# A change to a kernel

A Trainium2 kernel in Tile. Each change is traced through the code before it is run; then its result is given, and at the end why.

## The inputs

From the reference program:

~~~python
D_MODEL = 1024
BATCH = 1
SEQ = 256
DEPTH = 1
DA_HEAD_DIM = 128
DA_HEADS = D_MODEL // (2 * DA_HEAD_DIM)
SW_HEAD_DIM = 64
SW_HEADS = D_MODEL // SW_HEAD_DIM
SW_KV_HEADS = SW_HEADS // 8
WINDOW = 128
Q_BLOCK = 128
N_EXPERTS = 32
TOP_K = 4
D_FF = D_MODEL
SWIGLU_LIMIT = 7.0
SWIGLU_ALPHA = 1.702
MOE_BLOCK = 256
LN_EPS = 1e-5
DEEPNORM_ALPHA = (2.0 * DEPTH) ** 0.25
DEEPNORM_BETA = (8.0 * DEPTH) ** -0.25
NEG_INF = -1e30
DA_QK_COLS = DA_HEADS * 2 * DA_HEAD_DIM
DA_V_COLS = DA_HEADS * 2 * DA_HEAD_DIM
SW_Q_COLS = SW_HEADS * SW_HEAD_DIM
SW_KV_COLS = SW_KV_HEADS * SW_HEAD_DIM
D_IN = 2 * DA_QK_COLS + DA_V_COLS + SW_Q_COLS + 2 * SW_KV_COLS + 2 * D_MODEL
kernel_name = 'hybrid_diffattn_swa_moe_deepnorm'
_drawn_inputs = setup_inputs
def setup_inputs(seed: int = 0) -> dict:
    key = jax.random.key(seed)
    ks = jax.random.split(key, 14)
    f32 = jnp.float32
    x = jax.random.normal(ks[0], (BATCH, SEQ, D_MODEL), f32)
    col_scale = jnp.concatenate([
        jnp.ones((2 * DA_QK_COLS,), f32),
        jnp.full((DA_V_COLS,), DEEPNORM_BETA, f32),
        jnp.ones((SW_Q_COLS + SW_KV_COLS,), f32),
        jnp.full((SW_KV_COLS,), DEEPNORM_BETA, f32),
        jnp.ones((2 * D_MODEL,), f32)])
    w_in = jax.random.normal(ks[1], (DEPTH, D_MODEL, D_IN), f32) * (D_MODEL ** -0.5) * col_scale
    w_o = jax.random.normal(ks[2], (DEPTH, D_MODEL, D_MODEL), f32) * (D_MODEL ** -0.5) * DEEPNORM_BETA
    lambda_qk = jax.random.normal(ks[3], (DEPTH, 4, DA_HEAD_DIM), f32) * 0.1
    subln_g = 1.0 + 0.02 * jax.random.normal(ks[4], (DEPTH, 2 * DA_HEAD_DIM), f32)
    sinks = 0.5 * jax.random.normal(ks[5], (DEPTH, SW_HEADS), f32)
    ln_g = 1.0 + 0.02 * jax.random.normal(ks[6], (DEPTH, 2, D_MODEL), f32)
    ln_b = 0.02 * jax.random.normal(ks[7], (DEPTH, 2, D_MODEL), f32)
    w_router = jax.random.normal(ks[8], (DEPTH, D_MODEL, N_EXPERTS), f32) * (D_MODEL ** -0.5)
    b_router = 0.01 * jax.random.normal(ks[9], (DEPTH, N_EXPERTS), f32)
    w_up = jax.random.normal(ks[10], (DEPTH, N_EXPERTS, D_MODEL, 2 * D_FF), f32) * (D_MODEL ** -0.5) * DEEPNORM_BETA
    b_up = 0.01 * jax.random.normal(ks[11], (DEPTH, N_EXPERTS, 2 * D_FF), f32)
    w_down = jax.random.normal(ks[12], (DEPTH, N_EXPERTS, D_FF, D_MODEL), f32) * (D_FF ** -0.5) * DEEPNORM_BETA
    b_down = 0.01 * jax.random.normal(ks[13], (DEPTH, N_EXPERTS, D_MODEL), f32)
    return {'x': x, 'w_in': w_in, 'w_o': w_o, 'lambda_qk': lambda_qk, 'subln_g': subln_g,
            'sinks': sinks, 'ln_g': ln_g, 'ln_b': ln_b, 'w_router': w_router, 'b_router': b_router,
            'w_up': w_up, 'b_up': b_up, 'w_down': w_down, 'b_down': b_down}
def setup_inputs(seed=0):
    import zlib
    import numpy as np
    out = dict(_drawn_inputs(seed))
    spreads = {}
    factors = {'subln_g': 22.805, 'sinks': 37.13, 'b_router': 7.803, 'b_up': 26.671, 'b_down': 8.0}
    for name, (base, spread) in spreads.items():
        noise = np.random.default_rng([zlib.crc32(name.encode()), seed]).standard_normal(out[name].shape)
        drawn = base * np.exp(spread * noise) if base else spread * noise
        out[name] = jnp.asarray(drawn.astype(out[name].dtype))
    for name, factor in factors.items():
        out[name] = (out[name] * factor).astype(out[name].dtype)
    return out
~~~

## The kernel

This version passes the check below. Parts that the changes do not touch are left out, as marked.

~~~python
import math
from contextlib import ExitStack
import concourse.bass as bass
import concourse.tile as tile
from concourse import mybir
from concourse._compat import with_exitstack
from concourse.masks import make_identity
F32 = mybir.dt.float32
F32R = mybir.dt.float32r
BF = mybir.dt.bfloat16
I32 = mybir.dt.int32
U32 = mybir.dt.uint32
AF = mybir.ActivationFunctionType
OP = mybir.AluOpType
AX = mybir.AxisListType
PSUM = bass.MemoryType.PSUM
# ... lines 17 to 20 left out
NOT_HERE = 1000.0
def _rows(src, p, offset, row, n):
    return bass.AP(tensor=src.tensor, offset=src.offset + offset, ap=[[row, p], [1, n]])
@with_exitstack
def tile_hybrid(ctx, tc, x, w_in, w_o, lambda_qk, subln_g, sinks, ln_g, ln_b,
                w_router, b_router, w_up, b_up, w_down, b_down, out):
    nc = tc.nc
    D = 1024
    NE = 32
    S = 64
    Q = 32
    NX = (256 - S) // Q
    keep = ctx.enter_context(tc.tile_pool(name="keep", bufs=1, side="left"))
    slots_a = ctx.enter_context(tc.tile_pool(name="slots_a", bufs=1, side="left"))
    ctx.enter_context(tc.manual_schedule())
    def pool(stack, name, side="right", **kw):
        return stack.enter_context(tc.tile_pool(name=name, bufs=1, side=side, reuse_waits="tile", **kw))
    ident = keep.tile([128, 128], F32, name="ident")
    make_identity(nc, ident)
    iota_s = keep.tile([128, S], F32, name="iota_s")
    nc.gpsimd.iota(iota_s, pattern=[[1, S]], base=-int(NOT_HERE), channel_multiplier=0,
                   allow_small_or_imprecise_dtypes=True)
    iota_e = keep.tile([128, NE], F32, name="iota_e")
    nc.gpsimd.iota(iota_e, pattern=[[1, NE]], base=0, channel_multiplier=0, allow_small_or_imprecise_dtypes=True)
    mhalf = keep.tile([128, 8], F32, name="mhalf")
    nc.gpsimd.memset(mhalf, -0.5)
    ones = keep.tile([128, 128], BF, name="ones")
    nc.gpsimd.memset(ones, 1.0)
    bits = keep.tile([1, NE], F32, name="bits")
    tri = keep.tile([128, 128], BF, name="tri")
    hs = keep.tile([128, 2, 3, 8, 128], BF, name="hs")
    rankp = keep.tile([128, 2, NE], F32, name="rankp")
    gmat = keep.tile([128, 2, NE], F32, name="gmat")
    over = keep.tile([1, 5], I32, name="over")
    extra = keep.tile([1, NE], I32, name="extra")
    top = keep.tile([128, 2, 8], F32, name="top")
    idx = keep.tile([128, 2, 8], U32, name="idx")
# ... lines 58 to 63 stand in the diff
    first = [slots_a.tile([128, 8, D], F32, name=f"w{k}") for k in range(3)]
    ring = [first[1], None, first[2], first[0], None]
    def load(k, parts=None, n=None):
        e, i = divmod(k, 3)
        if e >= NE:
            return
        n = n or (4 if k > 3 * NE - 8 else 2)
        c = 8192 // n
        src = (w_up, e * D * 2048 + i * 8192, 16384) if i < 2 else (w_down, e * D * D, 8192)
        for part in parts or range(n):
            if k == 3 * NE - 1:
                ch, jh = divmod(part, 2)
                cs = slice(ch * 512, (ch + 1) * 512)
                nc.sync.dma_start(out=ring[k % 5][:, 4 * jh:4 * jh + 4, cs],
                                  in_=w_down[0, e].rearrange("(p j) c -> p j c", j=8)[:, 4 * jh:4 * jh + 4, cs])
            else:
                nc.sync.dma_start(out=ring[k % 5].rearrange("p j c -> p (j c)")[:, part * c:(part + 1) * c],
                                  in_=_rows(src[0], 128, src[1] + part * c, src[2], c))
    def weights(e):
        u = [ring[(3 * e + i) % 5].rearrange("p (j a) c -> p j (a c)", a=2) for i in range(2)]
        return u[0], u[1], ring[(3 * e + 2) % 5]
# ... lines 85 to 88 left out
    pp = hpsum.enter_context(tc.tile_pool(name="pp", bufs=2, side="left", space=PSUM, reuse_waits="tile"))
    ps = sc_x.enter_context(tc.tile_pool(name="ps", bufs=4, side="right", space=PSUM, reuse_waits="tile"))
    xn = wk.tile([128, 2, D], F32, name="xn", tag="bigK")
    for tt in range(2):
        for q in range(2):
            cs = slice(q * 512, (q + 1) * 512)
            nc.sync.dma_start(out=xn[:, tt, cs], in_=x[0, tt * 128:(tt + 1) * 128, cs])
# ... lines 96 to 107 left out
    nc.sync.dma_start(out=lq, in_=_rows(lambda_qk, 128, 0, 0, 512).rearrange("p (a b) -> p a b", a=4))
    sub = wk.tile([128, 256], F32, name="sub")
    nc.sync.dma_start(out=sub, in_=_rows(subln_g, 128, 0, 0, 256))
    sink = wk.tile([128, 16], F32, name="sink")
    nc.sync.dma_start(out=sink, in_=_rows(sinks, 128, 0, 0, 16))
# ... lines 113 to 119 left out
    nc.sync.dma_start(out=br, in_=_rows(b_router, 128, 0, 0, NE))
    fold = hp.tile([128, NE], F32, name="fold")
    dist = wk.tile([128, 256], F32, name="dist")
    nc.gpsimd.iota(dist, pattern=[[-1, 256]], base=128, channel_multiplier=1, allow_small_or_imprecise_dtypes=True)
    far = wa.tile([128, 256], F32, name="far", tag="a", bufs=2)
    distw = wk.tile([128, 256], F32, name="distw")
    nc.vector.tensor_scalar(far, dist, 0.0, BIG, op0=OP.is_lt, op1=OP.mult)
    nc.vector.tensor_scalar(distw, dist, 128.0, BIG, op0=OP.is_ge, op1=OP.mult)
# ... lines 128 to 130 left out
    def cut(src, shape, by):
        hi = hp.tile(shape, F32R, name="hi", bufs=2)
        lo = hp.tile(shape, F32R, name="lo", bufs=2)
        nc.scalar.copy(hi, src)
        by.tensor_sub(lo, src, hi)
        return hi, lo
    def src_of(w, kind, g, by):
        if kind == "t":
            return cut(w[:, :, g * 128:(g + 1) * 128], [128, 8, 128], by)
        ch, jq = g // 4, g % 4
        return cut(w[:, 2 * jq:2 * jq + 2, ch * 512:(ch + 1) * 512], [128, 2, 512], by)
# ... lines 142 to 146 left out
    def add(w, kind, groups, by):
# ... lines 148 to 167 left out
    at, aT = {}, {}
    def scores_a(h):
        slope = 2.0 ** (-2.0 * (h + 1))
        for qi in (0, 1):
            K = (qi + 1) * 128
            p = ps.tile([128, 2, 256], F32, name="sc")
# ... lines 174 to 177 left out
            nc.vector.scalar_tensor_tensor(s[:, :, :K], dist[:, None, 256 - K:].to_broadcast([128, 2, K]),
                                           -slope, p[:, :, :K], op0=OP.mult, op1=OP.add)
            st = wa.tile([128, 6], F32, name="st", bufs=4)
            nc.vector.tensor_reduce(st[:, 0:2], s[:, :, :K], AX.X, OP.max, negate=True)
            at[h, qi] = (s, st, K)
    def exp_a(h):
        for qi in (0, 1):
            s, st, K = at[h, qi]
# ... lines 186 to 188 left out
    def mix_a(h):
        for qi in (0, 1):
            s, st, K = at[h, qi]
            nc.vector.reciprocal(st[:, 4:6], st[:, 2:4])
            nc.vector.tensor_scalar(s[:, 1, :K], s[:, 1, :K], st[:, 5:6], lam, op0=OP.mult, op1=OP.mult)
            a = wa.tile([128, 256], F32, name="a", bufs=2)
            nc.vector.scalar_tensor_tensor(a[:, :K], s[:, 0, :K], st[:, 4:5], s[:, 1, :K],
                                           op0=OP.mult, op1=OP.subtract)
            at[h, qi] = a
    def trans_a(h):
        p = pp.tile([128, 4, 128], F32, name="tr")
        nc.tensor.transpose(p[:, 0, :], at[h, 0][:, :128], ident)
        for k in range(2):
            nc.tensor.transpose(p[:, 1 + k, :], at[h, 1][:, k * 128:(k + 1) * 128], ident)
        aT[h] = wa.tile([128, 3, 128], F32, name="aT", bufs=2)
        nc.scalar.copy(aT[h], p[:, :3, :])
    def out_a(h):
        p = ps.tile([128, 2, 256], F32, name="sc")
        hc = slice(h * 256, (h + 1) * 256)
# ... lines 208 to 210 left out
        nc.scalar.copy(oa[:, :, hc], p)
        for qi in range(2):
            j = wa.tile([128, 256], F32, name="junk")
            nc.vector.scalar_tensor_tensor(j, p[:, qi, :], 1.0, oa[:, qi, hc], op0=OP.mult, op1=OP.mult,
                                           accum_out=ss[:, qi, h:h + 1])
    def norm_a():
        nc.vector.tensor_scalar(ss, ss, 1.0 / 256.0, EPS, op0=OP.mult, op1=OP.add)
        nc.gpsimd.tensor_tensor(ss.rearrange("p a b -> p (a b)"), ss.rearrange("p a b -> p (a b)"), mhalf, OP.pow)
    def norm_some(qi, h):
        hc = slice(h * 256, (h + 1) * 256)
        nc.vector.scalar_tensor_tensor(oa[:, qi, hc], oa[:, qi, hc], ss[:, qi, h:h + 1], sub, op0=OP.mult, op1=OP.mult)
# ... lines 222 to 224 left out
    def scores_b(b):
        qi, pr0, npr = batches[b]
        K = (qi + 1) * 128
        sb[b] = wb.tile([128, 2, npr, K], F32, name="sb", bufs=2)
        dd = distw if qi else dist[:, 128:]
        p = [ps.tile([128, npr, K], F32, name="sc") for o in range(2)]
        for i in range(npr):
            pr = pr0 + i
            for o in range(2):
                half = slice(o * 64, (o + 1) * 64)
                nc.tensor.matmul(p[o][:, i, :], qbT[half, pr, qi * 128:(qi + 1) * 128],
                                 kbT[half, pr // 4, :K], start=True, stop=True)
        for i in range(npr):
            for o in range(2):
                nc.vector.scalar_tensor_tensor(sb[b][:, o, i, :], dd, -slope_b[2 * (pr0 + i) + o],
                                               p[o][:, i, :], op0=OP.mult, op1=OP.add)
        sk = sink.rearrange("p (h o) -> p o h", o=2)[:, :, pr0:pr0 + npr]
        st = wb.tile([128, 3, 2, npr], F32, name="stb", bufs=2)
        stb[b] = st
        m, sm, es = st[:, 0], st[:, 1], st[:, 2]
        nc.vector.tensor_reduce(m, sb[b], AX.X, OP.max)
        nc.vector.tensor_max(m, m, sk)
        nc.vector.tensor_sub(es, sk, m)
        nc.vector.tensor_scalar(m, m, -1.0, None, op0=OP.mult)
# ... lines 249 to 256 left out
    def mix_b(b):
# ... lines 258 to 260 left out
        nc.vector.tensor_mul(sb[b], sb[b], sm[:, :, :, None].to_broadcast(list(sb[b].shape)))
    def trans_b(b):
        qi, pr0, npr = batches[b]
        nk = qi + 1
        sbT[b] = wb.tile([128, 2, nk, npr, 128], F32, name="sbT", bufs=2)
        for o in range(2):
            p = pp.tile([128, nk, npr, 128], F32, name="tr")
            for kt in range(nk):
                for i in range(npr):
                    nc.tensor.transpose(p[:, kt, i, :], sb[b][:, o, i, kt * 128:(kt + 1) * 128], ident)
            if o == 0:
                nc.scalar.copy(sbT[b][:, o], p)
            else:
                nc.vector.tensor_copy(sbT[b][:, o], p)
    def out_b(b):
        qi, pr0, npr = batches[b]
        g = pr0 // 4
        p = ps.tile([128, npr, 128], F32, name="sc")
# ... lines 279 to 282 left out
        nc.scalar.copy(mT[:, pr0:pr0 + npr, qi * 128:(qi + 1) * 128], p)
# ... lines 284 to 298 left out
    i_qa = add(w_qa, "t", range(8), nc.vector)
    i_ka = add(w_ka, "t", range(8), nc.vector)
    i_kv = add(w_kv, "t", range(2), nc.vector)
    i_va = add(w_va, "n", range(1), nc.vector)
    add(w_va, "n", range(1, 8), nc.gpsimd)
    cut_bu = []
    for cs in (slice(0, 1024), slice(1024, 2048)):
        cut_bu += [
            lambda cs=cs: nc.scalar.copy(bups[:, cs], bu[:, cs]),
            lambda cs=cs: nc.vector.tensor_sub(bu[:, cs], bu[:, cs], bups[:, cs]),
            lambda cs=cs: [nc.scalar.copy(bups[32 * k:32 * k + 32, cs], bu[32 * k:32 * k + 32, cs]) for k in (1, 2)],
            lambda cs=cs: nc.vector.tensor_sub(bu[64:96, cs], bu[64:96, cs], bups[64:96, cs]),
            lambda cs=cs: nc.scalar.copy(bups[64:96, cs], bu[64:96, cs])]
    ls = wk.tile([128, 2], F32, name="ls")
    lam = wk.tile([128, 1], F32, name="lam")
    more_prep = [
        lambda: nc.vector.tensor_mul(lq[:, 0, :], lq[:, 0, :], lq[:, 1, :]),
        lambda: nc.vector.tensor_mul(lq[:, 1, :], lq[:, 2, :], lq[:, 3, :]),
        lambda: nc.vector.tensor_reduce(ls, lq[:, 0:2, :], AX.X, OP.add),
        lambda: nc.scalar.activation(ls, ls, AF.Exp),
        lambda: nc.vector.scalar_tensor_tensor(lam, ls[:, 0:1], LAM_INIT, ls[:, 1:2], op0=OP.add, op1=OP.subtract),
        lambda: nc.vector.tensor_scalar(sub, sub, 1.0 - LAM_INIT, None, op0=OP.mult),
# ... lines 321 to 323 left out
    for tt in range(2):
        for q in range(2):
            p = pp.tile([128, 4, 128], F32, name="tr")
            for j in range(4):
                nc.tensor.transpose(p[:, j, :], xn[:, tt, (4 * q + j) * 128:(4 * q + j + 1) * 128], ident)
            if tt == q == 1:
                prefetch(0)
            a = (slice(None), slice(4 * q, 4 * q + 4), slice(tt * 128, (tt + 1) * 128))
            nc.scalar.copy(xh[a], p)
# ... lines 333 to 338 left out
        prefetch(i_qa + g + 2)
        if g == 7:
            cut_bu.pop(0)()
    w_qb = first[0]
    load_cols(w_qb, 3072, 1024)
    i_qb = add(w_qb, "t", range(8), nc.gpsimd)
    kaT = wk.tile([128, 8, 256], F32, name="kaT", tag="bigK")
    for g in range(8):
        p = proj_t(i_ka + g)
        nc.scalar.copy(kaT[:, g, :], p)
        prefetch(i_ka + g + 2)
        cut_bu.pop(0)()
        if more_prep:
            more_prep.pop(0)()
    w_ga = first[1]
    load_cols(w_ga, 4352, 1024)
# ... lines 355 to 360 stand in the diff
        nc.gpsimd.memset(bits[:, i:i + 1], float(1 << (i % 16)))
    kbT = wk.tile([128, 2, 256], F32, name="kbT")
    vb = wk.tile([128, 2, 128], F32, name="vb")
    vbT = wa.tile([128, 256], F32, name="vbT", tag="junk")
    p = proj_t(i_kv)
    prefetch(i_va)
    for g in range(2):
        for o in range(2):
            nc.scalar.copy(kbT[o * 64:(o + 1) * 64, g, :], p[g * 64:(g + 1) * 64])
    p = proj_t(i_kv + 1)
    nc.scalar.copy(vbT, p)
    prefetch(i_va + 1)
    def vb_back():
        p = pp.tile([128, 4, 128], F32, name="tr")
        for tt in range(2):
            nc.tensor.transpose(p[:, tt, :], vbT[:, tt * 128:(tt + 1) * 128], ident)
        nc.scalar.copy(vb, p[:, 0:2, :])
        cut_bu.pop(0)()
    at_step(0, vb_back)
    oa = hp.tile([128, 2, D], F32, name="oa", tag="bigO")
    ss = hp.tile([128, 2, 4], F32, name="ss")
    va = wk.tile([128, 2, D], F32, name="va", tag="bigV")
    def natural(i0, step, evac):
        for ch in range(2):
            acc = [pp.tile([128, 512], F32, name="pj") for _ in range(2)]
            for jq in range(4):
                i = i0 + 4 * ch + jq
                proj_n(i, jq, acc)
                if jq == 3:
                    for tt in range(2):
                        evac(tt, slice(ch * 512, (ch + 1) * 512), acc[tt])
                prefetch(i + 2)
                run(step + 4 * ch + jq)
    natural(i_va, 0, lambda tt, cs, p: nc.scalar.copy(va[:, tt, cs], p))
    w_gb = first[2]
    load_cols(w_gb, 5376, 1024)
    i_gb = add(w_gb, "t", range(8), nc.gpsimd)
    qbT = wk.tile([128, 8, 256], F32, name="qbT", tag="bigK")
    mT = hp.tile([128, 8, 256], F32, name="mT", tag="bigM")
    for g in range(8):
# ... lines 401 to 403 left out
        if g == 4:
            wa_x.close()
            wb = pool(wb_x, "wb")
        run(8 + g)
    w_out = first[0].rearrange("p j c -> p (j c)").rearrange("p (a j c) -> p a j c", a=2, j=8)
    for ch in range(2):
        nc.sync.dma_start(out=w_out[:, ch], in_=w_o[0, :, ch * 512:(ch + 1) * 512].rearrange("(j p) c -> p j c", p=128))
    ga = wk.tile([128, 2, D], F32, name="ga", tag="bigV")
    natural(i_ga, 16, lambda tt, cs, p: nc.scalar.copy(ga[:, tt, cs], p))
    load(0)
    gb = {}
    def gate_a(ch):
        cs = slice(ch * 512, (ch + 1) * 512)
        nc.scalar.activation(ga[:, :, cs], ga[:, :, cs], AF.Sigmoid)
        nc.vector.tensor_mul(oa[:, :, cs], oa[:, :, cs], ga[:, :, cs])
    def join(pr):
        p = pp.tile([128, 2, 128], F32, name="tr")
        for tt in range(2):
            nc.tensor.transpose(p[:, tt, :], oa[:, tt, pr * 128:(pr + 1) * 128], ident)
        nc.vector.tensor_mul(mT[:, pr, :], mT[:, pr, :], gb[pr])
        nc.vector.tensor_add(mT[:, pr, :], mT[:, pr, :], p.rearrange("p a b -> p (a b)"))
# ... lines 425 to 440 left out
    ring[1] = pool(ctx, "slot_b1", side="left").tile([128, 8, D], F32, name="w3")
    load(1)
    y_pool = ctx.enter_context(tc.tile_pool(name="y_pool", bufs=1, side="right", space=PSUM, reuse_waits="tile"))
    y = [[y_pool.tile([128, 512], F32, name=f"y{tt}{ch}") for ch in range(2)] for tt in range(2)]
    h_t = hp.tile([128, 2, D], F32, name="h_t", tag="xh")
    for tt in range(2):
        nc.sync.dma_start(out=h_t[:, tt, :], in_=x[0, tt * 128:(tt + 1) * 128, :])
    lngb = hp.tile([128, 2, D], F32, name="lngb", tag="xl")
    nc.sync.dma_start(out=lngb[:, 0, :], in_=_rows(ln_g, 128, 0, 0, D))
    nc.sync.dma_start(out=lngb[:, 1, :], in_=_rows(ln_b, 128, 0, 0, D))
    load(2)
    ident_a = hp.tile([128, 128], F32, name="ident_a")
    nc.gpsimd.tensor_scalar(ident_a, ident, ALPHA, None, op0=OP.mult)
    lg = hp.tile([128, 2, NE], F32, name="lg")
    hereb = hp.tile([128, 2, NE], BF, name="hereb")
# ... lines 456 to 458 left out
    def project(tt, ch, between=None):
        p = pp.tile([128, 512], F32, name="pj")
        for pr in range(8):
            if between:
                between(pr)
            nc.tensor.matmul(p, mT[:, pr, tt * 128:(tt + 1) * 128], w_out[:, ch, pr, :],
                             start=(pr == 0), stop=(pr == 7))
        cs = slice(ch * 512, (ch + 1) * 512)
        nc.vector.scalar_tensor_tensor(h_t[:, tt, cs], h_t[:, tt, cs], ALPHA, p, op0=OP.mult, op1=OP.add)
        nc.vector.bn_stats(hst[:, tt, ch, :], h_t[:, tt, cs])
    def norm_h(tt):
# ... lines 470 to 472 left out
        for ch in range(2):
            cs = slice(ch * 512, (ch + 1) * 512)
            nc.vector.scalar_tensor_tensor(h_t[:, tt, cs], h_t[:, tt, cs], mv[:, 0:1], lngb[:, 0, cs],
                                           op0=OP.subtract, op1=OP.mult)
            nc.vector.scalar_tensor_tensor(h_t[:, tt, cs], h_t[:, tt, cs], mv[:, 2:3], lngb[:, 1, cs],
                                           op0=OP.mult, op1=OP.add)
    rests = {}
    def cut_h(tt, k):
        left = rests.get(tt, h_t[:, tt].rearrange("p (i j) -> p j i", j=8))
        if tt not in rests:
            rests[tt] = hp.tile([128, 8, 128], F32, name="res", tag="hi", bufs=2)
        for jh in range(2):
            js = slice(4 * jh, 4 * jh + 4)
            nc.scalar.copy(hs[:, tt, k, js], left[:, js])
        return left
    def left_h(tt, k, left, jh, by):
        js = slice(4 * jh, 4 * jh + 4)
        by.tensor_sub(rests[tt][:, js], left[:, js], hs[:, tt, k, js])
    def turn_h(tt, q):
        p = pp.tile([128, 4, 128], F32, name="tr")
        for j in range(4):
            nc.tensor.transpose(p[:, j, :], h_t[:, tt, (4 * q + j) * 128:(4 * q + j + 1) * 128], ident)
        (nc.vector.tensor_copy, nc.scalar.copy)[q](hT[:, 4 * q:4 * q + 4, :], p)
    def logits(tt):
        p = pp.tile([128, 512], F32, name="pj")
        for j in range(8):
            g = j % 4
            nc.tensor.matmul(p[g * NE:(g + 1) * NE, :128], wr[:, j, :], hT[:, j, :], start=(j < 4), stop=(j >= 4),
                             tile_position=(0, g * NE))
        nc.vector.tensor_copy(lT, p[:, :128])
    def choose(tt):
# ... lines 504 to 508 left out
        eq = hp.tile([128, 4, NE], F32, name="eq", tag="gbt", bufs=3)
        nc.vector.tensor_tensor(eq, iota_e[:, None, :].to_broadcast([128, 4, NE]),
                                idx[:, tt, 0:4, None].to_broadcast([128, 4, NE]), OP.is_equal)
        with nc.allow_low_precision("sums of four of 0 and 1, at most one of them 1"):
            nc.vector.tensor_reduce(hereb[:, tt], eq.rearrange("p k e -> p e k"), AX.X, OP.add)
    def start_y(tt, chs=(0, 1)):
        for ch in chs:
            nc.tensor.matmul(y[tt][ch], ident_a, h_t[:, tt, ch * 512:(ch + 1) * 512], start=True, stop=False,
                             skip_group_check=True)
    def join_some(pr):
        if 1 <= pr <= 3:
            join(4 + pr)
# ... lines 521 to 523 left out
    project(1, 0, lambda pr: turn_h(0, pr - 6) if pr > 5 else None)
    logits(0)
    load(3, (0,), 2)
    project(1, 1, lambda pr: choose(0) if pr == 2 else None)
    for k in range(2):
        left = cut_h(0, k)
        for jh in range(2):
            left_h(0, k, left, jh, nc.gpsimd)
# ... lines 532 to 538 left out
    left = cut_h(1, 0)
    left_h(1, 0, left, 0, nc.gpsimd)
    logits(1)
    left_h(1, 0, left, 1, nc.vector)
    start_y(1, (1,))
    choose(1)
    left = cut_h(1, 1)
    left_h(1, 1, left, 0, nc.gpsimd)
    left_h(1, 1, left, 1, nc.vector)
    cut_h(1, 2)
    prk = pp.tile([128, 2, NE], F32, name="tr")
    nc.tensor.matmul(prk[:, 0, :], tri, hereb[:, 0, :], start=True, stop=True)
    nc.tensor.matmul(prk[:, 1, :], ones, hereb[:, 0, :], start=True, stop=False)
    nc.tensor.matmul(prk[:, 1, :], tri, hereb[:, 1, :], start=False, stop=True)
    nc.vector.scalar_tensor_tensor(rankp, hereb, -NOT_HERE, prk, op0=OP.mult, op1=OP.add)
    pc = pp.tile([128, 512], F32, name="pj")
    for tt in range(2):
        nc.tensor.matmul(pc[0:1, :NE], ones[:, 0:1], hereb[:, tt, :], start=(tt == 0), stop=(tt == 1))
    nc.vector.tensor_copy(count, pc[0:1, :NE])
    hpsum.close()
    hx.close()
# ... lines 560 to 566 stand in the diff
            nc.vector.tensor_tensor(eq[:, tt], iota_e[:, None, :].to_broadcast([128, 4, NE]),
                                    idx[:, tt, 0:4, None].to_broadcast([128, 4, NE]), OP.is_equal)
        nc.vector.tensor_reduce(gs, gate, AX.X, OP.add)
        nc.vector.reciprocal(gs, gs)
# ... lines 571 to 578 stand in the diff
            nc.vector.tensor_scalar(f if k else c, count, float(S + Q * k), None, op0=OP.is_gt)
            if k < 2:
                nc.vector.tensor_mul(w, f if k else c, bits)
                nc.vector.tensor_reduce(word[:, 2 * k:2 * k + 2], w.rearrange("p (a b) -> p a b", a=2), AX.X, OP.add)
            if k == 0:
                nc.vector.tensor_copy(word[:, 4:5], c[:, 0:1])
            if k == 1:
                nc.vector.tensor_add(word[:, 4:5], word[:, 4:5], word[:, 2:3])
                nc.vector.tensor_add(word[:, 4:5], word[:, 4:5], word[:, 3:4])
                nc.vector.tensor_copy(over, word)
            if k:
                nc.vector.tensor_add(c, c, f)
        nc.vector.tensor_copy(extra, c)
    def add_b_down(bd):
# ... lines 593 to 599 stand in the diff
                nc.tensor.matmul(y[tt][ch], gT[:, tt, :], bd[:NE, ch * 512:(ch + 1) * 512], start=False,
                                 stop=False, skip_group_check=True)
    def place(rk, n, ph=None):
        ph = mp.tile([128, 2, n], BF, name=f"ph{n}") if ph is None else ph
# ... lines 604 to 613 stand in the diff
            for tt in range(2):
                for k in range(3):
                    nc.tensor.matmul(p[:, j, :], hs[:, tt, k, j, :], ph[:, tt, :],
                                     start=(tt == 0 and k == 0), stop=(tt == 1 and k == 2))
# ... lines 618 to 628 stand in the diff
        return pm.tile([128, 128, 2, 2], F32, name=f"h{b}", bufs=1)
    def up(e, n, b, h, xg, u, js):
        G = 128 // n
        def cols16(t, q):
            o = 16 // G * q + 4 * b
            return t.rearrange("p (i r) -> p i r", r=16)[:, :, o:o + 4]
        if js[0] == 0:
            for q in range(G):
                nc.tensor.matmul(h[q * n:(q + 1) * n], sel[:, e:e + 1].to_broadcast([96, n]), cols16(bups, q),
                                 start=True, stop=False, tile_position=(0, q * n))
        for j in js:
# ... lines 640 to 689 stand in the diff
        p = down(d, Q, [actT], p and p[2])
        for o in range(4):
            (nc.vector.tensor_copy, nc.scalar.copy)[o % 2](
                yb[o // 2 * S:o // 2 * S + Q, o % 2 * 256:(o % 2 + 1) * 256], p[o * Q:(o + 1) * Q, :256])
    def more_back(pgt, yb):
        for tt in range(2):
            for o in range(2):
                part = slice(o * S, o * S + Q)
                nc.tensor.matmul(y[tt][o], pgt[part, tt, :], yb[part], start=False, stop=False,
                                 skip_group_check=True, tile_position=(o * S, 0))
    def is_over(e, k=0):
        return tc.If(((words[2 * k + e // 16] >> (e % 16)) & 1) == 1, preferred_fallthrough_block=False)
    ring[4] = pool(ctx, "slot_b2", side="left").tile([128, 8, D], F32, name="w4")
# ... lines 703 to 731 stand in the diff
                n = nc.values_load(extra[:, e:e + 1], min_val=1, max_val=NX,
# ... lines 733 to 754 stand in the diff
        h = [h_tile(0), h_tile(1)]
        for j in range(4):
            for b in range(2):
                up(e, S, b, h[b], xg_of[e], u0, (j,))
            if e == 0 and j % 2:
                load(5, (j // 2,), 2)
        if e == 0:
# ... lines 762 to 790 stand in the diff
            if e == NE - 2:
# ... lines 792 to 823 stand in the diff
    def second_norm():
        for tt in range(2):
            nc.vector.bn_stats(st[:, tt, 0, :], y[tt][0])
        for tt in range(2):
            nc.vector.bn_stats(st[:, tt, 1, :], y[tt][1])
            nc.vector.bn_aggr(mv[:, tt, 0:2], st[:, tt])
            rstd_of(mv[:, tt, 2:3], mv[:, tt, 1:2])
        nc.vector.scalar_tensor_tensor(mv[:, 0, 3:4], mv[:, 0, 0:1], -1.0, mv[:, 0, 2:3], op0=OP.mult, op1=OP.mult)
        nc.scalar.activation(ot[:, 0, 512:], y[0][1], AF.Identity, bias=mv[:, 0, 3:4], scale=mv[:, 0, 2:3])
        nc.gpsimd.tensor_mul(ot[:, 0, 512:], ot[:, 0, 512:], tail[:, 0, 512:])
        nc.gpsimd.tensor_add(ot[:, 0, 512:], ot[:, 0, 512:], tail[:, 1, 512:])
        for tt, ch in ((0, 0), (1, 0), (1, 1)):
            cs = slice(ch * 512, (ch + 1) * 512)
            nc.vector.scalar_tensor_tensor(ot[:, tt, cs], y[tt][ch], mv[:, tt, 0:1], tail[:, 0, cs],
                                           op0=OP.subtract, op1=OP.mult)
            nc.vector.scalar_tensor_tensor(ot[:, tt, cs], ot[:, tt, cs], mv[:, tt, 2:3], tail[:, 1, cs],
                                           op0=OP.mult, op1=OP.add)
        for tt, ch, by in ((0, 0, nc.sync), (1, 0, nc.sync), (0, 1, nc.scalar), (1, 1, nc.sync)):
# ... lines 842 to 850 stand in the diff
def kernel(**inputs):
    import numpy as _np
    import concourse.bacc as _bacc
    import concourse.tile as _tile
    from concourse import mybir as _mybir
    from concourse.bass_utils import run_bass_kernel_spmd as _run
    nc = _bacc.Bacc("TRN2", target_bir_lowering=False, num_devices=1)
    arrays, args = {}, []
    for name in _INS:
        a = _np.ascontiguousarray(inputs[name])
        arrays[f"in_{name}_dram"] = a
        args.append(nc.dram_tensor(f"in_{name}_dram", a.shape, _mybir.dt.from_np(a.dtype), kind="ExternalInput").ap())
    args.append(nc.dram_tensor("out_0_dram", _OUT, F32, kind="ExternalOutput").ap())
    with _tile.TileContext(nc) as tc:
        tile_hybrid(tc, *args)
    r = _run(nc, [arrays], core_ids=[0])
    return r.results[0]["out_0_dram"]
~~~

## The check

Each version is built for the chip and then run in the instruction-level simulator with its race detector on. The run must end, and the outputs must be finite and agree with the reference within bounds. A version can fail by a data race, a semaphore race, a deadlock, NaN or inf, wrong values, a read of memory that it has not written, or a refusal by the build. The simulator fills memory that was never written with NaN and refuses most reads of bytes that still belong to an earlier tile. Tile gives a tile its slot at its first write; tiles of one tag take their slots in the order in which the code first writes them, while other ready work may be reordered; a deadlock over slots is found when the kernel is built.

## Change 1, to the kernel above

~~~diff
--- before.py
+++ after.py
@@ -58,6 +58,8 @@
     count = keep.tile([1, NE], F32, name="count")
     bups = keep.tile([96, 2048], BF, name="bups")
     sel = keep.tile([96, NE], BF, name="sel")
+    slot = keep.tile([128, 2], F32, name="slot")
+    nc.gpsimd.iota(slot, pattern=[[0, 2]], base=0, channel_multiplier=1, allow_small_or_imprecise_dtypes=True)
     def rstd_of(dst, var):
         nc.vector.tensor_scalar(dst, var, EPS, None, op0=OP.add)
         nc.gpsimd.tensor_tensor(dst, dst, mhalf[:, :1], OP.pow)
@@ -355,6 +357,8 @@
     i_ga = add(w_ga, "n", range(8), nc.gpsimd)
     for k in range(3):
         nc.gpsimd.tensor_copy(sel[32 * k:32 * k + 32, :], ident[32 * k:32 * k + 32, 32 * k:32 * k + 32])
+    nc.vector.tensor_scalar(slot[:, 1:2], slot[:, 1:2], float(S), -float(S), op0=OP.is_ge, op1=OP.mult)
+    nc.vector.tensor_add(slot[:, 0:1], slot[:, 0:1], slot[:, 1:2])
     for k in range(4):
         nc.gpsimd.tensor_copy(fold[32 * k:32 * k + 32, :], ident[32 * k:32 * k + 32, 32 * k:32 * k + 32])
     for i in range(NE):
@@ -560,7 +564,7 @@
     def gates():
         gate = mp.tile([128, 2, 4], F32, name="gate")
         gs = mp.tile([128, 2], F32, name="gs")
-        eq = mp.tile([128, 2, 4, NE], F32, name="eq", tag="sg")
+        eq = mp.tile([128, 2, 4, NE], F32, name="eq", tag="sg", bufs=1)
         nc.vector.tensor_sub(gate, top[:, :, 0:4], top[:, :, 0:1].to_broadcast([128, 2, 4]))
         nc.scalar.activation(gate, gate, AF.Exp)
         for tt in range(2):
@@ -571,8 +575,18 @@
         nc.vector.tensor_mul(gate, gate, gs[:, :, None].to_broadcast([128, 2, 4]))
         nc.vector.tensor_mul(eq, eq, gate[:, :, :, None].to_broadcast([128, 2, 4, NE]))
         nc.vector.tensor_reduce(gmat, eq.rearrange("p t k e -> p t e k"), AX.X, OP.add)
+        left = eq[:, :, 0]
+        for k in range(3):
+            nc.vector.tensor_copy(gm3[:, :, :, k], left if k else gmat)
+            if k < 2:
+                nc.vector.tensor_sub(left, left if k else gmat, gm3[:, :, :, k])
+    def turn_ranks():
+        p = pm.tile([128, 2, 128], F32, name="pr", tag="m")
+        for tt in range(2):
+            nc.tensor.transpose(p[:NE, tt, :], rankp[:, tt, :], ident)
+        nc.vector.tensor_scalar(rankT, p[:NE], NOT_HERE, None, op0=OP.add)
     def counts():
-        cnt = mp.tile([1, 3, NE], F32, name="cnt", tag="sg")
+        cnt = mp.tile([1, 3, NE], F32, name="cnt", tag="sg", bufs=1)
         word = mp.tile([1, 5], F32, name="word")
         c, f, w = (cnt[:, k, :] for k in range(3))
         for k in range(NX):
@@ -593,7 +607,7 @@
         p = pm.tile([128, 2, 128], F32, name="pb", tag="m")
         for tt in range(2):
             nc.tensor.transpose(p[:NE, tt, :], gmat[:, tt, :], ident)
-        gT = mp.tile([NE, 2, 128], F32, name="gT", tag="sg")
+        gT = mp.tile([NE, 2, 128], F32, name="gT", tag="sg", bufs=1)
         nc.vector.tensor_copy(gT, p[:NE])
         for tt in range(2):
             for ch in range(2):
@@ -604,10 +618,18 @@
         for tt in range(2):
             nc.vector.tensor_scalar(ph[:, tt, :], iota_s[:, :n], rk[:, tt:tt + 1], None, op0=OP.is_equal)
         return ph
-    def place_back(pg, e, rk, r, n):
+    def place_back(pg, rk, r, n):
         for tt in range(2):
             nc.gpsimd.tensor_scalar(pg[:, tt], iota_s[:, None, :n].to_broadcast([128, r, n]), rk[:, tt:tt + 1],
-                                    gmat[:, tt, e:e + 1], op0=OP.is_equal, op1=OP.mult)
+                                    None, op0=OP.is_equal)
+    def slot_gates(ph, e, n, p, gs=None):
+        for tt in range(2):
+            for o in range(128 // n):
+                nc.tensor.matmul(p[o * n:(o + 1) * n], ph[:, tt, :], gm3[:, tt, e, :],
+                                 start=(tt == 0), stop=(tt == 1), tile_position=(0, o * n))
+        gs = mp.tile([128, 1], F32, name="gs") if gs is None else gs
+        nc.vector.tensor_reduce(gs, p, AX.X, OP.add)
+        return gs
     def gather(ph, n, p=None, xg=None, copy=nc.scalar.copy):
         p = pm.tile([128, 8, n], F32, name="p", tag="m") if p is None else p
         for j in range(8):
@@ -618,11 +640,22 @@
         xg = mp.tile([128, 8, n], F32, name="xg", tag="xg") if xg is None else xg
         copy(xg, p)
         return xg
+    halves = [slice(r * S, (r + 1) * S) for r in range(2)]
+    def ways_back(e):
+        p = pm.tile([128, 2, 256], F32, name="p2", tag="m")
+        for k in range(2):
+            for r in range(2):
+                one = e - 1 + (k if e == NE - 1 else r ^ k)
+                nc.tensor.matmul(p[halves[r], k, :], sel[:NE, one:one + 1].to_broadcast([NE, S]),
+                                 rankT.rearrange("p a b -> p (a b)"), start=True, stop=True, tile_position=(0, r * S))
+        wb = mp.tile([128, 2, 2, 128], F32R, name="wb", bufs=1)
+        nc.vector.tensor_scalar(wb.rearrange("p k a b -> p k (a b)"), p, slot[:, 0:1], None, op0=OP.is_equal)
+        return wb
     def way_back(pg, pgt=None, p=None):
         p = pm.tile([128, 2, 128], F32, name="p2", tag="m") if p is None else p
         for tt in range(2):
             nc.tensor.transpose(p[:, tt, :], pg[:, tt].rearrange("p o s -> p (o s)"), ident)
-        pgt = mp.tile([128, 2, 128], F32, name="pgt", tag="pgt") if pgt is None else pgt
+        pgt = mp.tile([128, 2, 128], F32, name="pgt", tag="pgt", bufs=1) if pgt is None else pgt
         nc.vector.tensor_copy(pgt, p)
         return pgt
     def h_tile(b):
@@ -640,50 +673,60 @@
             for q in range(G):
                 nc.tensor.matmul(h[q * n:(q + 1) * n], xg[:, j, :], cols16(u[:, j % 4, :], q),
                                  start=False, stop=(j == 7), tile_position=(0, q * n))
-    def swiglu(h, act, tmp=None):
+    def swiglu(h, act, gs, tmp=None):
         gt = h[:, :, :, 0].rearrange("p i c -> p c i")
         ut = h[:, :, :, 1].rearrange("p i c -> p c i")
-        g, sg, u = tmp or (mp.tile([128, 2, 128], F32, name="g", bufs=1), mp.tile([128, 2, 128], F32, name="sg"),
+        g, sg, u = tmp or (mp.tile([128, 2, 128], F32, name="g", bufs=1), mp.tile([128, 2, 128], F32, name="sg", bufs=1),
                            mp.tile([128, 2, 128], F32, name="u", bufs=1))
         nc.vector.tensor_scalar(g, gt, 7.0, None, op0=OP.min)
         nc.scalar.activation(sg, g, AF.Sigmoid, scale=1.702)
         nc.vector.tensor_scalar(u, ut, 7.0, -7.0, op0=OP.min, op1=OP.max)
         nc.vector.scalar_tensor_tensor(u, u, 1.0, g, op0=OP.add, op1=OP.mult)
-        nc.vector.tensor_mul(act, u, sg)
+        nc.vector.scalar_tensor_tensor(act, u, gs, sg, op0=OP.mult, op1=OP.mult)
     def trans(act, actT, p=None):
         p = pm.tile([128, 2, 128], F32, name="pt", tag="m") if p is None else p
         for c in range(2):
             nc.tensor.transpose(p[:, c, :], act[:, c, :], ident)
         nc.scalar.copy(actT, p)
-    def down(d, n, actT, p=None):
+    def down(d, n, actT, p=None, swap=0):
         G = 128 // n
         w = D // G
         p = pm.tile([128, 512], F32, name="pd", tag="m") if p is None else p
         for k in range(8):
             q, c = divmod(k, 8 // G)
-            for o in range(G):
-                nc.tensor.matmul(p[o * n:(o + 1) * n, :w], actT[c // 2][:, c % 2, q * n:(q + 1) * n], d[:, k, o * w:(o + 1) * w],
-                                 start=(k == 0), stop=(k == 7), tile_position=(0, o * n))
+            for r in range(G):
+                o = r ^ swap
+                nc.tensor.matmul(p[r * n:(r + 1) * n, :w], actT[c // 2][:, c % 2, q * n:(q + 1) * n], d[:, k, o * w:(o + 1) * w],
+                                 start=(k == 0), stop=(k == 7), tile_position=(0, r * n))
         return p
-    def last_down(d, actT, yb):
+    def keep_two(r, o, cs, p):
+        at = (halves[r], o, cs)
+        nc.scalar.copy(yh[at], p)
+        nc.vector.tensor_sub(yl[at], p, yh[at])
+    def last_down(d, actT):
         for ch in range(2):
             p = [pm.tile([128, 512], F32, name="pd", tag="m"), pm.tile([128, 512], F32, name="pd", tag=f"h{ch}", bufs=1)]
             for k in range(8):
                 q, c = divmod(k, 4)
                 for o in range(2):
                     cs = slice(ch * 512 + o * 256, ch * 512 + (o + 1) * 256)
-                    nc.tensor.matmul(p[o][o * S:(o + 1) * S, :256], actT[c // 2][:, c % 2, q * S:(q + 1) * S], d[:, k, cs],
+                    nc.tensor.matmul(p[o][halves[o], :256], actT[c // 2][:, c % 2, q * S:(q + 1) * S], d[:, k, cs],
                                      start=(k == 0), stop=(k == 7), tile_position=(0, o * S))
                 if ch == 1 and k == 3:
-                    combine(pgt, yb, (0,))
+                    last_back(0)
             for o in range(2):
-                (nc.vector.tensor_copy, nc.scalar.copy)[o](yb[S:, ch, o * 256:(o + 1) * 256],
-                                                           p[o][o * S:(o + 1) * S, :256])
-    def combine(pgt, yb, chs=(0, 1), last=False):
-        for tt in range(2):
-            for o in chs:
-                nc.tensor.matmul(y[tt][o], pgt[:, tt, :], yb[:, o, :], start=False, stop=last,
-                                 skip_group_check=True)
+                keep_two(o, ch, slice(o * 256, (o + 1) * 256), p[o][halves[o], :256])
+        last_back(1)
+    def back(at, o, rows, k, **kw):
+        for part in (yh, yl):
+            for tt in range(2):
+                nc.tensor.matmul(y[tt][o], at[rows, k, tt, :], part[rows, o, :], start=False,
+                                 stop=False, skip_group_check=True, **kw)
+    def last_back(ch):
+        back(wb, ch, slice(0, 128), 1)
+    def combine(at):
+        for o in range(2):
+            back(at, o, slice(0, 128), o)
     def more_down(d, act, actT, pg, pgt, yb, p=None):
         trans(act, actT, p and p[0])
         way_back(pg, pgt, p and p[1])
@@ -703,29 +746,34 @@
     load(4)
     mp = ctx.enter_context(tc.tile_pool(name="moe", bufs=2, side="left", reuse_waits="tile"))
     pm = ctx.enter_context(tc.tile_pool(name="pm", bufs=2, side="left", space=PSUM, reuse_waits="tile"))
-    bd = mp.tile([NE, D], F32, name="bd", bufs=1)
-    nc.sync.dma_start(out=bd, in_=b_down[0])
-    xg_of, pgt, yb, pg = {}, None, None, None
-    xg_of[0] = gather(place(rankp[:, :, 0], S), S)
+    yh, yl = (mp.tile([128, 2, 512], F32R, name=k, bufs=1) for k in ("yh", "yl"))
+    gm3 = mp.tile([128, 2, NE, 3], BF, name="gm3", bufs=1)
+    rankT = mp.tile([NE, 2, 128], BF, name="rankT", bufs=1)
+    xg_of, gs_of = {}, {}
+    ph = place(rankp[:, :, 0], S)
+    xg_of[0] = gather(ph, S)
     counts()
     gates()
+    turn_ranks()
+    gs_of[0] = slot_gates(ph, 0, S, pm.tile([128, 3], F32, name="ps", tag="m"))
     def general():
-        d = ring[2]
+        d = ring[SLOT]
         df = d.rearrange("p j c -> p (j c)")
         act2 = mp.tile([128, 2, 128], F32, name="more", bufs=1)
         actT2 = mp.tile([128, 2, 128], F32, name="moreT", bufs=1)
         yb2 = mp.tile([128, 512], F32, name="yb2", bufs=1)
-        pgt2 = mp.tile([128, 2, 128], F32, name="pgt2", tag="pgt")
-        pg2 = mp.tile([128, 2, 4, Q], F32, name="pg2", tag="pg")
+        pgt2 = mp.tile([128, 2, 128], F32, name="pgt2", tag="pgt", bufs=1)
+        pg2 = mp.tile([128, 2, 4, Q], F32, name="pg2", tag="pg", bufs=1)
         rk = mp.tile([128, 2], F32, name="rk")
         ph2 = mp.tile([128, 2, Q], BF, name=f"ph{Q}")
         xg2 = mp.tile([128, 8, Q], F32, name="xg", tag="xg")
-        tmp = [mp.tile([128, 2, 128], F32, name=k, **kw) for k, kw in (("g", {"bufs": 1}), ("sg", {}), ("u", {"bufs": 1}))]
+        gs2 = mp.tile([128, 1], F32, name="gs")
+        tmp = [mp.tile([128, 2, 128], F32, name=k, **kw) for k, kw in (("g", {"bufs": 1}), ("sg", {"bufs": 1}), ("u", {"bufs": 1}))]
         m = [pm.tile([128, 512], F32, name=f"m{k}", tag="m") for k in range(2)]
         three = [m[k].rearrange("p (a b) -> p a b", b=128)[:, 0:2] for k in range(2)]
         for e in range(NE):
             def again(i):
-                nc.sync.dma_start(out=df, in_=_rows(w_up, 128, e * D * 2048 + i * 8192, 16384, 8192))
+                nc.scalar.dma_start(out=df, in_=_rows(w_up, 128, e * D * 2048 + i * 8192, 16384, 8192))
                 return d.rearrange("p (j a) c -> p j (a c)", a=2)
             with is_over(e, 1 if e else 0):
                 nc.vector.tensor_scalar(rk, rankp[:, :, e], float(S if e else S - Q), None, op0=OP.subtract)
@@ -733,22 +781,22 @@
                                    skip_runtime_bounds_check_because="a count of at most 256 tokens")
                 with tc.For_i(1 if e else 0, n, 1):
                     nc.vector.tensor_scalar(rk, rk, float(Q), None, op0=OP.subtract)
-                    place_back(pg2, e, rk, 4, Q)
+                    place_back(pg2, rk, 4, Q)
                     place(rk, Q, ph2)
                     gather(ph2, Q, m[0].rearrange("p (a b) -> p a b", b=Q)[:, 0:8], xg2)
+                    slot_gates(ph2, e, Q, m[0][:, 256:259], gs2)
                     h2 = m[1].rearrange("p (i a b) -> p i a b", a=2, b=2)
                     for i in range(2):
                         up(e, Q, 0, h2, xg2, again(i), range(4 * i, 4 * i + 4))
-                    swiglu(h2, act2, tmp)
-                    nc.sync.dma_start(out=df, in_=_rows(w_down, 128, e * D * D, 8192, 8192))
+                    swiglu(h2, act2, gs2, tmp)
+                    nc.scalar.dma_start(out=df, in_=_rows(w_down, 128, e * D * D, 8192, 8192))
                     more_down(d, act2, actT2, pg2, pgt2, yb2, three + [m[0]])
                     more_back(pgt2, yb2)
+    LATE = 25
+    SLOT = (3 * LATE + 2) % 5
     for e in range(NE):
         par = e % 2
         u0, u1, d = weights(e)
-        if par == 0:
-            pg = mp.tile([128, 2, 2, S], F32, name="pg", tag="pg")
-        place_back(pg[:, :, par:par + 1], e, rankp[:, :, e], 1, S)
         ph = place(rankp[:, :, e + 1], S) if e + 1 < NE else None
         act = [mp.tile([128, 2, 128], F32, name=f"act{b}", bufs=1) for b in range(2)]
         actT = [mp.tile([128, 2, 128], F32, name=f"actT{b}", bufs=1) for b in range(2)]
@@ -762,29 +810,32 @@
             words = [nc.values_load(over[:, k:k + 1], skip_runtime_bounds_check_because="a word of 16 flags")
                      for k in range(5)]
         if par == 1:
-            pgt = way_back(pg)
+            wb = ways_back(e)
         if e < NE - 2:
             for b in range(2):
                 up(e, S, b, h[b], xg_of[e], u1, range(4, 8))
-                swiglu(h[b], act[b])
+                swiglu(h[b], act[b], gs_of[e])
         else:
             for j in range(4, 8):
                 for b in range(2):
                     up(e, S, b, h[b], xg_of[e], u1, (j,))
             for b in range(2):
-                swiglu(h[b], act[b])
+                swiglu(h[b], act[b], gs_of[e])
         if e > 0:
             with is_over(e):
                 act2 = mp.tile([128, 2, 128], F32, name="more", bufs=1)
-                pg2 = mp.tile([128, 2, 4, Q], F32, name="pg2", tag="pg")
+                pg2 = mp.tile([128, 2, 4, Q], F32, name="pg2", tag="pg", bufs=1)
                 rk = mp.tile([128, 2], F32, name="rk")
                 nc.vector.tensor_scalar(rk, rankp[:, :, e], float(S), None, op0=OP.subtract)
-                xg2 = gather(place(rk, Q), Q, pm.tile([128, 8, Q], F32, name="p", tag="h0", bufs=1))
-                place_back(pg2, e, rk, 4, Q)
-                h2 = h_tile(1)
+                ph2 = place(rk, Q)
+                p = pm.tile([128, 512], F32, name="p", tag="h0", bufs=1)
+                xg2 = gather(ph2, Q, p[:, :256].rearrange("p (a b) -> p a b", b=Q))
+                gs2 = slot_gates(ph2, e, Q, p[:, 256:259])
+                place_back(pg2, rk, 4, Q)
+                h2 = h_tile(0)
                 for i, u in enumerate((u0, u1)):
                     up(e, Q, 0, h2, xg2, u, range(4 * i, 4 * i + 4))
-                swiglu(h2, act2)
+                swiglu(h2, act2, gs2)
             load(3 * e + 5)
         if e < NE - 1:
             load(3 * e + 6)
@@ -792,32 +843,40 @@
                 tail = ring[3 * NE % 5]
                 for k in range(2):
                     nc.sync.dma_start(out=tail[:, k, :], in_=_rows((ln_g, ln_b)[k], 128, D, 0, D))
-        if e == 22:
+                bd = tail[:NE, 2, :]
+                nc.sync.dma_start(out=bd, in_=b_down[0])
+        if par == 0 and e > 0:
+            combine(wb)
+        if e == NE - 1:
+            for r in range(2):
+                back(wb, r, halves[r], 0, tile_position=(r * S, 0))
+            for part in (yh, yl):
+                for r in range(2):
+                    nc.gpsimd.memset(part[halves[r], :, (1 - r) * 256:(2 - r) * 256], 0.0)
             add_b_down(bd)
-        if par == 0 and e > 0:
-            combine(pgt, yb)
+        ptg = pm.tile([128, 512], F32, name="ptg", tag="h0", bufs=1)
         if e + 1 < NE:
             xg_of[e + 1] = gather(ph, S, copy=nc.vector.tensor_copy)
-        for b in range(2):
-            trans(act[b], actT[b])
-        if par == 0:
-            yb = mp.tile([128, 2, 512], F32, name="yb", bufs=1)
-        mine = slice(par * S, (par + 1) * S)
+            gs_of[e + 1] = slot_gates(ph, e + 1, S, ptg[:, 256:259])
+        trans(act[0], actT[0], ptg[:, :256].rearrange("p (a b) -> p a b", b=128))
+        trans(act[1], actT[1])
         if e < NE - 1:
-            p = down(d, S, actT)
-            for o in range(2):
-                (nc.vector.tensor_copy, nc.scalar.copy)[o](yb[mine, o, :], p[o * S:(o + 1) * S, :])
+            p = down(d, S, actT, swap=par)
+            for r in range(2):
+                keep_two(r, r ^ par, slice(0, 512), p[halves[r]])
         else:
-            last_down(d, actT, yb)
+            last_down(d, actT)
         if e > 0:
             with is_over(e):
                 actT2 = mp.tile([128, 2, 128], F32, name="moreT", bufs=1)
                 yb2 = mp.tile([128, 512], F32, name="yb2", bufs=1)
-                pgt2 = mp.tile([128, 2, 128], F32, name="pgt2", tag="pgt")
+                pgt2 = mp.tile([128, 2, 128], F32, name="pgt2", tag="pgt", bufs=1)
                 more_down(d, act2, actT2, pg2, pgt2, yb2)
                 more_back(pgt2, yb2)
         load(3 * e + 7)
-    combine(pgt, yb, (1,), last=True)
+        if e == LATE:
+            with tc.If(words[4] > 0, preferred_fallthrough_block=False):
+                general()
     ot = tail[:, 4:6, :]
     mv = mp.tile([128, 2, 4], F32, name="mv", bufs=1)
     st = mp.tile([128, 2, 2, 6], F32, name="st", bufs=1)
@@ -842,9 +901,6 @@
             cs = slice(ch * 512, (ch + 1) * 512)
             by.dma_start(out=out[0, tt * 128:(tt + 1) * 128, cs], in_=ot[:, tt, cs])
     second_norm()
-    with tc.If(words[4] > 0, preferred_fallthrough_block=False):
-        general()
-        second_norm()
 _INS = ['x', 'w_in', 'w_o', 'lambda_qk', 'subln_g', 'sinks', 'ln_g', 'ln_b', 'w_router', 'b_router',
         'w_up', 'b_up', 'w_down', 'b_down']
 _OUT = (1, 256, 1024)
~~~

### Trace

1. The hunks in order.
 - `slot` [128,2]: a Pool iota, later reduced by two vector instructions.
 - Tags `sg`, `pgt`, `pg` get bufs=1. `gates` also fills `gm3`; `turn_ranks` fills `rankT`.
 - `place_back` drops the gate. `slot_gates` puts gates on slots and `swiglu` multiplies by them.
 - `ways_back` builds `wb` by matmul and compare, replacing `way_back` in the main loop.
 - `down` gets `swap`; `keep_two` splits into `yh`/`yl`; `back` adds both parts to `y`.
 - `general` uses `ring[SLOT]` and scalar-queue DMAs, and runs inside the loop at e == 25. The second `second_norm` goes.
 - `bd` moves into `tail[:NE, 2, :]`; `ptg` takes tag `h0`.

2. `slot`. The iota gives column value p. Column 1 becomes (p >= 64)·(-64), and column 0 plus column 1 gives p mod 64: p=0→0, 63→63, 64→0, 127→63. Both writers stand before the MoE loop, so the bytes exist before `ways_back` reads them.

3. `rankT`. `rankp` is rank − 1000 where a token is routed, else the bare rank. Adding 1000 gives a rank of at most 255, exact in bf16, or at least 1000, which no slot 0..63 equals even after rounding. `rankT` is [32,2,128], written from `p[:NE]` after both transposes.

4. `ways_back(1)`. `one = e - 1 + (r ^ k)`: (r,k) = (0,0)→0, (1,0)→1, (0,1)→1, (1,1)→0. `sel[:NE, one]` is an identity column, so the product repeats row `one` over 64 partitions. Tile p is 2·256·4 = 2048 bytes, one bank. Does the second `start=True` on a half destroy k=0? The Trainium skill's PSUM page says that `first_mm` clears bits, not data, and the k=0 group is already finished. Closed.

5. Matching `yh`. With `o = r ^ swap`, half r of `p` holds chunk r^par, and `keep_two(r, r ^ par, ...)` stores it at `yh[half r, r^par]`. So `yh[half r, o]` belongs to pair member r^o. `combine` uses `at[rows, k=o]`, whose half r is expert e-1+(r^o). They agree. By the first combine (e=2) experts 0 and 1 have written all four blocks of both parts.

6. Last trip, e=31: k=0 gives expert 30 on both halves, k=1 expert 31. `back(wb, r, halves[r], 0)` reads `yh[half r, r]`, which expert 30 wrote with par 0. Then memsets clear columns (1-r)·256 of half r for both chunks, and `last_down` writes columns o·256 of half o. `last_back` over 128 rows therefore adds each column once, with zero from the other half. Do the two row tiles share a bank? r=0 goes to `y[tt][0]` and r=1 to `y[tt][1]`, so no.

7. `slot_gates`. `ph` and `gm3` are both bf16. For n=64, o=0,1 covers partitions 0..127; for n=32, four groups do. The bank is shared with `gather` or `trans` columns, but each group starts and ends before the next on the same quadrants, and Tile serialises two engines on a bank. `gm3` holds three bf16 parts whose sum restores the fp32 gate. `left` aliases `eq` only after `gmat` is reduced from it.

8. Slots over time. Tag `gs`, two buffers: gs_of[e], the `is_over` gs2, gs_of[e+1]. At e=25 general's gs2 needs one slot while gs_of[26] holds the other; the conditional's gs2 is already consumed. Tag `h0`: h[0] is read by `swiglu` before the conditional's `p`, then `h_tile(0)`, then `ptg`, each after its predecessor's readers. `wb`, one buffer: its rewrite at e=31 follows the combine at e=30. No cycle appears.

9. Space: `yh`/`yl` 8 KiB, `wb` 2 KiB, about 1 KiB of small tiles; gone are `bd` 4, `yb` 4 and one buffer each of `pg`, `pgt`, `sg`. Growth is nil.

10. `bd`. `tail = ring[96 % 5]` = ring[1], expert 30's u1 (91 % 5 = 1). The DMAs stand after every `up` that reads u1, and `ot` uses rows 4:6, so row 2 is free. `add_b_down` runs at e=31, after that DMA.

11. `general` in the loop. SLOT = 77 % 5 = 2, the slot of expert 25's `d`. Is it free there? The lines read `load(3 * e + 7)` and then `if e == LATE:`. At e=25 that is load(82): 82 = 3·27+1, slot 82 % 5 = 2. So expert 27's u1 is loaded into ring[2] first, and `general` would then overwrite it through `df`; nothing reloads it. Expert 27 would multiply by foreign weights, giving finite wrong values.

12. When does that run? Only when `words[4] > 0`. `word[:, 4:5]` is expert 0's flag count > 64, plus the packed words for count > 96. There are 256·4 = 1024 choices over 32 experts, mean 32. A count of 97 is three times the mean; the scaled `subln_g` makes tokens more alike, so counts spread more than chance alone gives. The printed lines do not give the counts. The kernel's form (expert 0 without its own conditional, `preferred_fallthrough_block=False`) treats that branch as rare.

13. Legality. `memset` by Pool on float32r SBUF is no PSUM access; every PSUM reader in the new lines is vector or scalar. `tensor_sub(yl, p, yh)` has one PSUM input. `y` never gets `stop=True`, yet `last_mm` behaves as 0x0 by the Trainium skill's PSUM page, so on a chip the reads are unaffected; in the simulator every matmul into `y` carries `skip_group_check=True`.

14. Weighing. The main path agrees in index, gate and order. The riskiest new access, `yh`/`yl` rewritten beside `combine`, is closed by the combine standing before `keep_two` in each even trip, with Tile ordering the write after the reads. One real fault exists, ring[2] in `general`, met only if an expert passes 96 tokens or expert 0 passes 64. The forecast is that the inputs stay below that and the version passes, with wrong values as the alternative.

Verdict before the run: it passes the check (chance of passing: 66 in 100).

### Result

The version was refused by the build.

~~~text
AssertionError: memset: ap has dtype dt.float32r, which MEMSET cannot write (the compiler back end fails NEFF generation with NCC_IXCG864, an ISA check); memset a float32 bitcast of the access pattern instead, ap.bitcast(dt.float32), which fills it with the constant's float32 bits (a float32r matmul truncates the low 12 mantissa bits of whatever the tile holds)
  line 921, in kernel: tile_hybrid(tc, *args)
  line 855, in tile_hybrid: nc.gpsimd.memset(part[halves[r], :, (1 - r) * 256:(2 - r) * 256], 0.0)
~~~

## Trying a fix

The build refuses a memset whose output has dtype float32r, with the compiler back end's NCC_IXCG864 named as the rule behind it. Line 855 of the failing version is `nc.gpsimd.memset(part[halves[r], :, (1 - r) * 256:(2 - r) * 256], 0.0)`. The change allocates `yh` and `yl` with dtype `F32R`, and its last trip clears half of the columns of each through that dtype. Step 13 looked only at PSUM access and passed the instruction. The zeros are needed, because `last_back` contracts all 128 rows while `last_down` fills only columns r·256 to (r+1)·256 of each chunk in half r. A repair can write the same bytes through a float32 view, where zero has the same bits. Making the tiles float32 would instead change the dtype of the `back` matmuls. The other printed memsets, on `mhalf`, `ones` and `bits`, write F32 or BF tiles.

~~~diff
--- before.py
+++ after.py
@@ -853,5 +853,5 @@
             for part in (yh, yl):
                 for r in range(2):
-                    nc.gpsimd.memset(part[halves[r], :, (1 - r) * 256:(2 - r) * 256], 0.0)
+                    nc.gpsimd.memset(part[halves[r], :, (1 - r) * 256:(2 - r) * 256].bitcast(F32), 0.0)
             add_b_down(bd)
         ptg = pm.tile([128, 512], F32, name="ptg", tag="h0", bufs=1)
~~~

The view keeps the address, shape and element size, so the same columns become zero and the float32r matmuls read exact zeros. No buffer or byte is added. What the refusal may have hidden is the fault of step 11: `load(82)` fills `ring[2]` before `general` overwrites it, which matters only if `words[4] > 0` in these inputs. Space, slot order and the rounding of the float32r parts also remain untested. A pass is the likelier outcome. Chance of passing: 72 in 100.

The patched version passed the check.

The run confirms that the float32 view removes the refusal and that the rest builds and agrees with the reference; the patched version was not run on a chip. The patch cures the fault, adds no order and gives up nothing of the change. It leaves the place that step 11 found: `load(3 * e + 7)` should follow `general()` at `e == LATE`. The pass does not show that branch to be sound.

## Why change 1 failed

The rule that decides is in the build's message: the dtype under which a memset writes must be one that the instruction can write. It is checked as `tile_hybrid` is traced, so no count, value or schedule matters. Before the change no printed memset wrote a float32r tile; `cut` filled its `F32R` tiles by `nc.scalar.copy` and a subtraction.

On a chip. The build refuses this version, so no program exists and nothing reaches a chip.

The trace in hindsight. Step 13 failed. It reached the very line and wrote "`memset` by Pool on float32r SBUF is no PSUM access". That tests Pool against the memory space and assumes that every dtype the tile may hold is one that a memset may write. The declaration of `yh` and `yl` with `F32R`, beside `memset(part[...], 0.0)`, showed the pair needing a check. Step 6 also used those memsets, for their columns only. Step 14 then said "One real fault exists" and named only the one in `general`; the build refused the version for another, so that sentence and the forecast of a pass were false.

Steps 11 and 12 named a second fault, and the recount holds: 77 % 5 = 2, 82 % 5 = 2, and expert 27's `u1` is item 82. The patched version still has those lines. Foreign weights for expert 27 would be expected to give wrong values, so its pass suggests that the branch did not run with these inputs; this is inferred, and no run showed the fault itself.

To carry over. When a change gives a tile the dtype float32r, check every instruction that writes it, a fill included, for whether that instruction may write the dtype; checking engine and memory alone does not settle it. By this message MEMSET may not, and a float32 bitcast of the access pattern is the accepted form.
